# A change to a kernel

A Trainium2 kernel in raw Bass. Each change is traced through the code before it is run; then its result is given, and at the end why.

## The inputs

From the reference program:

~~~python
D_MODEL = 1024
BATCH = 1
SEQ = 128
DEPTH = 1
DEC_BATCH = 1
DEC_SEQ = 512
PAST_LEN = 128
GRID_W = 64
POS_BASE = 10000.0
CONV_K = 5
GDN_HEADS = 8
GDN_DK = 128
GDN_DV = 128
GDN_CHUNK = 64
SSD_HEADS = 32
SSD_P = 64
SSD_INNER = SSD_HEADS * SSD_P
SSD_GROUPS = 4
SSD_N = 128
SSD_CHUNK = 128
N_GROUPS = 4
EXPERTS_PER_GROUP = 8
N_EXPERTS = N_GROUPS * EXPERTS_PER_GROUP
TOP_K_IN_GROUP = 2
D_EXPERT = 256
DT_MIN = 0.001
DT_MAX = 0.1
EPS = 1e-6
ALPHA = (2.0 * DEPTH) ** 0.25
IN_SPLITS = (2 * GDN_HEADS * GDN_DK + GDN_HEADS * GDN_DV, GDN_HEADS * GDN_DV, 2 * GDN_HEADS, 2 * GDN_HEADS,
             SSD_INNER + 2 * SSD_GROUPS * SSD_N, SSD_INNER, 2 * SSD_HEADS, 2 * D_MODEL)
IN_COLS = sum(IN_SPLITS)
kernel_name = "bidir_gdn_ssd_hiermoe_prefix_dit"
~~~

The reference program's inputs, by name, type and shape:

~~~text
x_prompt: float32 [1, 128, 1024]
x_sample: float32 [1, 512, 1024]
state_gdn: float32 [1, 1, 2, 8, 128, 128]
state_ssd: float32 [1, 1, 2, 32, 64, 128]
c: float32 [1, 1024]
c_ctx: float32 [1024]
w_ada: float32 [1, 1024, 6144]
b_ada: float32 [1, 6144]
w_in: float32 [1, 1024, 11360]
gdn_conv_w: float32 [1, 5, 3072]
gdn_conv_b: float32 [1, 3072]
gdn_a_log: float32 [1, 2, 8]
gdn_dt_bias: float32 [1, 2, 8]
gdn_norm_w: float32 [1, 128]
w_gdn_out: float32 [1, 1024, 1024]
ssd_conv_w: float32 [1, 5, 3072]
ssd_conv_b: float32 [1, 3072]
ssd_a_log: float32 [1, 2, 32]
ssd_dt_bias: float32 [1, 2, 32]
ssd_d: float32 [1, 32]
ssd_norm_w: float32 [1, 2048]
w_ssd_out: float32 [1, 2048, 1024]
w_o: float32 [1, 1024, 1024]
ln1_g: float32 [1, 1024]
ln1_b: float32 [1, 1024]
w_router_group: float32 [1, 1024, 4]
b_router_group: float32 [1, 4]
w_router_expert: float32 [1, 1024, 32]
b_router_expert: float32 [1, 32]
w_exp_gate: float32 [1, 32, 1024, 256]
w_exp_up: float32 [1, 32, 1024, 256]
w_exp_down: float32 [1, 32, 256, 1024]
ln2_g: float32 [1, 1024]
ln2_b: float32 [1, 1024]
~~~

## The kernel

This version passes the check below. Parts that the changes do not touch are left out, as marked.

~~~python
from contextlib import ExitStack
import numpy as np
import concourse.bass as bass
from concourse import mybir
F32 = mybir.dt.float32
I32 = mybir.dt.int32
U32 = mybir.dt.uint32
ACT = mybir.ActivationFunctionType
ALU = mybir.AluOpType
AX = mybir.AxisListType
P = 128
SEQ, DEC = 128, 512
NT = (SEQ + DEC) // P
T = NT * P
D = 1024
KD = D // P
# ... lines 17 to 28 left out
NX = 32
XG, XE = 4, 8
# ... lines 31 to 34 left out
CW = PADW - 4
LAT = SEQ + 4
(C_ID, C_LE, C_GE, C_GT, C_LT, C_ONE, C_N1F, C_N1B) = range(8)
# ... lines 38 to 53 left out
SLOT = 64
QUART = 32
NFIX, NBIG, NMID = 6, 5, 11
NSMALL = NX - NFIX - NBIG - NMID
# ... lines 58 to 61 left out
NMORE = (2 * T + NSMALL * (SLOT - QUART - 1)) // SLOT
# ... lines 63 to 66 left out
NOWHERE = 1 << 20
(S_E, S_GRP, S_PAIR, S_MORE, S_KEY, S_STEP) = (0, NX, NX + XG, NX + XG + 2 * NT, NX + XG + 2 * NT + NMORE, 2 * NX + XG + 2 * NT + NMORE)
NSTEP = T // SLOT
# ... lines 70 to 73 left out
NCOL = S_ROW
# ... lines 75 to 81 left out
    last = np.concatenate([P * (1 + np.arange(NP)), np.arange(P)])
# ... lines 83 to 100 left out
class Steps:
    def __init__(self, eng, sem, base=0, held=False):
        self.eng, self.sem, self.base, self.n, self.held = eng, sem, base, 0, held
    def add(self, ins):
        ins.then_inc(self.sem, 1)
        self.n += 1
    def wait(self, back=0):
# ... lines 108 to 111 left out
    def link(self, ins):
        self.add(ins)
        self.wait()
# ... lines 115 to 118 left out
def build(nc, x_prompt, x_sample, state_gdn, state_ssd, c, c_ctx, w_ada, b_ada, w_in, gdn_conv_w, gdn_conv_b,
# ... lines 120 to 123 left out
    top = ExitStack()
    def sb(name, shape, dt=F32, where=None):
        return (where or top).enter_context(nc.sbuf_tensor(name, shape, dt))
    before = []
    def stage(fn, *args):
        stack, taken = ExitStack(), []
        def sem(name):
            taken.append(stack.enter_context(nc.semaphore(name)))
            return taken[-1]
# ... lines 133 to 142 left out
    sem = lambda name: top.enter_context(nc.semaphore(name))
    with top:
        bank = [top.enter_context(nc.psum_tensor(f"bank{i}", [P, 512], F32)) for i in range(8)]
        cst = sb("cst", [P, NC_, P])
        cols = sb("cols", [P, NCOL])
        half = sb("half", [P, 16])
        C = lambda n: cst[:, n, :]
# ... lines 150 to 156 left out
        with mix_stack:
# ... lines 158 to 187 left out
            with tail:
# ... lines 189 to 196 left out
                EW = KD * 2 * FX + FX // P * D
# ... lines 198 to 202 left out
                GU = KD * 2 * FX
                wgu = [gu_at(ap) for ap in (ring[:, 0:GU], ring[:, EW:EW + GU], kept[:, 0:GU], beside[:, :], shared[:, 0:GU], sixth[:, 0:GU])]
                wdn = [dn_at(ap) for ap in (ring[:, GU:EW], ring[:, EW + GU:2 * EW], kept[:, GU:EW], kept[:, EW:2 * EW - GU], shared[:, GU:EW], sixth[:, GU:EW])]
# ... lines 206 to 215 left out
def condition(nc, sb, sem, bank, cst, C, cols, hT, cT, modT, cwT, vecT, half, shared, first_in, x_prompt, x_sample, c,
# ... lines 217 to 221 left out
    with own:
        S = lambda name, shape, dt=F32: sb(name, shape, dt, own)
# ... lines 224 to 249 left out
        with nc.Block() as block:
# ... lines 251 to 272 left out
            def _(act):
# ... lines 274 to 285 left out
                act.dma_start(cols[:, :], small[:, 0:NCOL]).then_inc(cols_in, 16)
# ... lines 287 to 310 left out
            def _(dve):
# ... lines 312 to 319 left out
                def norm(t):
# ... lines 321 to 329 left out
                    dve.tensor_scalar(out=xn[:, t, :], in0=x[:, t, :], scalar1=mv[:, t, 0:1], scalar2=rstd[:, t:t + 1],
                                      op0=ALU.subtract, op1=ALU.mult).then_inc(xn_ready, 1)
# ... lines 332 to 406 left out
def statistics(nc, sb, sem, bank, cst, C, hT, ST, ws, bias, alog, shared, first_in, runs, rows_out, gruns, gates_out):
    own = ExitStack()
    with own:
        S = lambda name, shape, dt=F32: sb(name, shape, dt, own)
# ... lines 411 to 434 left out
        with nc.Block() as block:
# ... lines 436 to 467 left out
            def _(sp):
# ... lines 469 to 472 left out
                for d in range(2):
                    for row, t0, m in ((32 * d, 0, 3), (64 + 32 * d, 3, NT - 3)):
                        sp.dma_start(gruns[:, d, t0:t0 + m, :], gtab[row:row + GH, 0:m, :]).then_inc(gates_out, 16)
# ... lines 476 to 497 left out
            def _(dve):
                st = Steps(dve, own_dve)
                TT, TS = dve.tensor_tensor, dve.tensor_scalar
# ... lines 501 to 512 left out
                TS(out=flat(u), in0=flat(e), scalar1=1.0, scalar2=None, op0=ALU.add).then_inc(u_ready, 1)
# ... lines 514 to 529 left out
                TS(out=lnd[:, :, :], in0=z[:, :, 2 * GH:NST], scalar1=1e-37, scalar2=None, op0=ALU.max).then_inc(floor_ready, 1)
# ... lines 531 to 546 left out
def deltanet(nc, sb, sem, bank, cst, C, hT, ST, cwT, vecT, half, shared, gruns, gates_out, oT, levels, w_in, w_gdn_out, state_gdn, new_gdn, kept):
    own = ExitStack()
    with own:
        S = lambda name, shape, dt=F32: sb(name, shape, dt, own)
        NU = 2 * NT
# ... lines 552 to 574 left out
        X = kept[:, 8 * T:10 * T].rearrange("p (u n) -> p u n", u=NU)
# ... lines 576 to 584 left out
        both = S("gboth", [P, 2, NT, P])
# ... lines 586 to 597 left out
        KQB = ((0, 2), (2, 2), (4, 1))
# ... lines 599 to 616 left out
        with nc.Block() as block:
# ... lines 618 to 660 left out
            def _(pe):
# ... lines 662 to 708 left out
                def products(n, par, b):
                    t0, m = KQB[b]
# ... lines 711 to 919 left out
            def _(act):
# ... lines 921 to 958 left out
                def keep_att(n, par):
                    act.wait_ge(s["g_KQ"], 3 * n + 3)
                    for b, (t0, m) in enumerate(KQB):
                        act.copy(att[:, par, BW, t0:t0 + m, :], xdv(b).rearrange("p (t a n) -> p t a n", a=2, n=P)[:, :, 1, :]).then_inc(s["g_att"], 1)
# ... lines 963 to 1119 left out
            def _(dve):
                TT, TS, STT = dve.tensor_tensor, dve.tensor_scalar, dve.scalar_tensor_tensor
                st = Steps(dve, s["g_dve"])
                def begin(n, par):
# ... lines 1124 to 1130 left out
                    TS(out=neg[:, par, :, :], in0=cur[:, par, 1, :, :], scalar1=-1.0, scalar2=None, op0=ALU.mult).then_inc(s["g_cur"], 1)
                def convolve(n, j, first=False):
                    to, x = conv[:, j % 2, :], padded[:, j % 2, :]
                    for k in range(TAPS):
                        if k == 0:
# ... lines 1136 to 1140 left out
                            ins = TS(out=to, in0=x[:, 0:CW], scalar1=cw[:, 0, j:j + 1], scalar2=cb[:, j:j + 1], op0=ALU.mult, op1=ALU.add)
                        else:
                            ins = STT(out=to, in0=x[:, k:k + CW], scalar=cw[:, k, j:j + 1], in1=to, op0=ALU.mult, op1=ALU.add)
                        if k < TAPS - 1:
                            st.link(ins)
                        else:
                            ins.then_inc(s["g_conv"], 1)
# ... lines 1148 to 1153 left out
                def keep_sums(n, a):
                    dve.wait_ge(s["g_sumk" if a else "g_sumq"], n + 1)
                    at = 2 * P + a * NT
                    TS(out=ssum[:, a, :], in0=bank[7][:, at:at + NT], scalar1=EPS, scalar2=None, op0=ALU.add).then_inc(s["g_ssk" if a else "g_ssq"], 1)
# ... lines 1158 to 1173 left out
                def keep_M(n, d, b):
# ... lines 1175 to 1177 left out
                    t0, m = KQB[b]
# ... lines 1179 to 1193 left out
                def mask_X(h, l):
                    for g, (u0, m) in enumerate(GROUPS):
# ... lines 1196 to 1205 left out
                        ins = TT(out=X[:, u0:u0 + m, :], in0=tiles4(xdv(g)), in1=mask, op=ALU.mult)
                        if g < 2:
                            ins.then_inc(s["g_Xkept"], 1)
                        else:
                            st.link(ins)
                            TT(out=X[:, u0:u0 + m, :], in0=X[:, u0:u0 + m, :], in1=cst[:, C_ID:C_ID + 1, :].broadcast_to([P, m, P]), op=ALU.add).then_inc(s["g_Xkept"], 1)
# ... lines 1212 to 1220 left out
                def gated(h):
                    dve.wait_ge(s["g_oturn"], h + 1)
                    STT(out=oT[:, bass.ds(h, 1), SEQ - P:4 * P], in0=bank[6][:, :].unsqueeze(1), scalar=vecT[:, 48:49], in1=zg[:, 0:4 * P].unsqueeze(1), op0=ALU.mult, op1=ALU.mult)
                    STT(out=oT[:, bass.ds(h, 1), 4 * P:T], in0=bank[7][:, P:2 * P].unsqueeze(1), scalar=vecT[:, 48:49], in1=zg[:, 4 * P:T].unsqueeze(1), op0=ALU.mult, op1=ALU.mult).then_inc(s["g_head"], 1)
# ... lines 1225 to 1301 left out
                TS(out=pen[:, :, :], in0=cst[:, C_LE:C_GE + 1, :], scalar1=-1.0, scalar2=1e30, op0=ALU.add, op1=ALU.mult).then_inc(s["g_pen"], 1)
# ... lines 1303 to 1327 left out
def ssd(nc, sb, sem, bank, cst, C, hT, ST, cwT, vecT, half, shared, first_in, runs, rows_out, yT, w_in, ssd_d, state_ssd, new_ssd, kept):
    own = ExitStack()
    with own:
        S = lambda name, shape, dt=F32: sb(name, shape, dt, own)
# ... lines 1332 to 1334 left out
        NU = 2 * NT
        NR = 6
# ... lines 1337 to 1376 left out
        s_row = [sem(f"s_row{n}") for n in range(NR)]
# ... lines 1378 to 1383 left out
        with nc.Block() as block:
# ... lines 1385 to 1681 left out
            def _(dve):
                TT, TS, STT = dve.tensor_tensor, dve.tensor_scalar, dve.scalar_tensor_tensor
# ... lines 1684 to 1696 left out
                def convolve(g, n):
# ... lines 1698 to 1700 left out
                    for k in range(1, TAPS):
                        ins = STT(out=c3, in0=padded[:, n % 3, k:k + CW], scalar=cw[:, k, n:n + 1], in1=c3, op0=ALU.mult, op1=ALU.add)
                        if k < TAPS - 1:
                            st.link(ins)
                        else:
                            ins.then_inc(s["s_conv"], 1)
# ... lines 1707 to 1715 left out
                def decayed(g, t):
# ... lines 1717 to 1720 left out
                    TT(out=even, in0=even, in1=bank[CB][:, t % 2 * P:t % 2 * P + P].unsqueeze(1).broadcast_to([P, HG, P]), op=ALU.mult).then_inc(s["s_M"], 1)
# ... lines 1722 to 1734 left out
                def beyond(g, p):
                    dve.wait_ge(s["s_ykept"], 5 * g + p + 1)
                    for d, t in enumerate(CHAIN[p]):
                        TT(out=hv(tmp), in0=hv(bank[YOFF + d][:, :]), in1=cur[:, 1, t, d, :].unsqueeze(2).broadcast_to([P, HG, SP_]), op=ALU.mult).then_inc(s["s_yoffkept"], 1)
# ... lines 1739 to 1747 left out
                TS(out=pen[:, :, :], in0=cst[:, C_LE:C_GE + 1, :], scalar1=-1.0, scalar2=FAR_OFF, op0=ALU.add, op1=ALU.mult).then_inc(s["s_pen"], 1)
# ... lines 1749 to 1754 left out
                for g in range(SG):
# ... lines 1756 to 1776 left out
                    for t in range(NT):
                        TS(out=ysum[:, t, :], in0=ysum[:, t, :], scalar1=ysc[:, t:t + 1], scalar2=None, op0=ALU.mult).then_inc(s["s_yn"], 1)
# ... lines 1779 to 1782 left out
def skip(pool, s, TT, g, t, ysum, xt, dg, hv):
    TT(out=hv(ysum[:, t, :]), in0=hv(xt[:, t, :]), in1=dg[:, :].unsqueeze(2).broadcast_to([P, HG, SP_]), op=ALU.mult).then_inc(s["s_dx"], 1)
def merge(nc, sb, sem, bank, hT, oT, yT, ST, mT, shared, cT, ada, w_ada, b_ada, w_in, w_gdn_out, w_ssd_out, kept, wo, wo_in, w_o):
    own = ExitStack()
    with own:
        S = lambda name, shape, dt=F32: sb(name, shape, dt, own)
# ... lines 1789 to 1824 left out
        with nc.Block() as block:
# ... lines 1826 to 1861 left out
            def _(pool):
                TT = pool.tensor_tensor
                pool.memset(brow[:, :, :], 0.0).then_inc(b_blank, 1)
                def third(n, u):
                    _, b12, _, b22, _, _, _ = quarters(u)
                    pool.wait_ge(t_one, n + 1)
                    TT(out=b12, in0=b22, in1=b12, op=ALU.subtract).then_inc(t_three, 1)
                for u in range(NUNIT):
                    a11, a12, a21, a22 = weights(u)
                    pool.wait_ge(m_sum, u + 1)
                    TT(out=a21, in0=a11, in1=a21, op=ALU.subtract).then_inc(m_sum3, 1)
# ... lines 1873 to 1876 left out
            def _(pe):
# ... lines 1878 to 1884 left out
                for u in range(NUNIT):
                    a11, a12, s3, a22 = weights(u)
                    b11, t3, b21, b22, t1, t2, t4 = quarters(u)
# ... lines 1888 to 1936 left out
            def _(dve):
                TT, STT = dve.tensor_tensor, dve.scalar_tensor_tensor
                st = Steps(dve, own_dve)
                def add_weights(u):
# ... lines 1941 to 1947 left out
                    st.link(TT(out=s2, in0=s1, in1=a11, op=ALU.subtract))
                    TT(out=s4, in0=a12, in1=s2, op=ALU.subtract).then_inc(m_sum, 1)
                def turn(u):
                    b11, b12, b21, b22, t1, t2, t4 = quarters(u)
                    TT(out=t1, in0=b12, in1=b11, op=ALU.subtract).then_inc(t_one, 1)
                    dve.wait_ge(t_one, (0, NGATE, NO, NO + 1).index(u) + 1)
                    st.link(TT(out=t2, in0=b22, in1=t1, op=ALU.subtract))
                    TT(out=t4, in0=b21, in1=t2, op=ALU.subtract).then_inc(t_all, 1)
                def finish(u, n, t, a, b):
                    here = slice(HT * t, HT * (t + 1))
# ... lines 1958 to 2001 left out
def route(nc, sb, sem, bank, C, cols, small, xg, idxs, got, half, mT, ada, pos, x_prompt, x_sample, w_o, ln1_g, ln1_b, w_router_group,
          b_router_group, w_router_expert, b_router_expert, h2d, x1d, lists, yd, idx, slots, wts, more, order, wgu, wdn, sixth, wo, wo_in, pt, w_exp_gate, w_exp_up, w_exp_down):
    own = ExitStack()
    with own:
        S = lambda name, shape, dt=F32: sb(name, shape, dt, own)
        NR = XG + NX
        wr = S("wr", [P, KD, NR])
        br = S("br", [P, NR])
# ... lines 2010 to 2020 left out
        h2 = S("h2", [P, 2, D])
        h2T = S("h2T", [P, KD, P])
        lo = S("lo", [P, NT, NR])
        gmax = S("gmax", [P, NT, 1])
        gsh = S("gsh", [P, NT, XG])
        gex = S("gex", [P, NT, XG])
        gsum = S("gsum", [P, NT, 1])
        eq = S("eq", [P, NT, XG])
        rank = S("rank", [P, NT, 1])
        les = S("les", [P, NT, XE])
        top = S("top8", [P, NT, 8])
        topi = S("topi", [P, NT, 8], U32)
        eid = S("eid", [P, NT, 2])
        gidx = S("gidx", [P, NT, 1])
        dif = S("dif", [P, NT, 1])
        tex = S("tex", [P, NT, 1])
        oh = g1[:, :, :].rearrange("p a n -> p (a n)")[:, 2 * NT * P:2 * NT * (P + NX)].rearrange("p (a t e) -> p a t e", a=2, t=NT)
        both = S("both", [P, NT, NX])
# ... lines 2039 to 2043 left out
        nmore = S("nmore", [P, NX])
        upto = S("upto", [P, NX])
        far = S("far", [P, NX])
        spare = sc2[:, :, :].rearrange("p a n -> p (a n)")
        past = spare[:, 0:NT * NX].rearrange("p (t e) -> p t e", t=NT)
        later = spare[:, NT * NX:(NT + NMORE) * NX].rearrange("p (m e) -> p m e", e=NX)
        steps = spare[:, (NT + NMORE) * NX:(NT + NMORE + NSTEP) * NX].rearrange("p (e a) -> p e a", e=NX)
        lsel = spare[:, (NT + NMORE + NSTEP) * NX:(2 * NT + NMORE + NSTEP) * NX].rearrange("p (t g e) -> p t g e", t=NT, g=XG)
        rks, knee, ends2 = (spare[:, (NT + NMORE + NSTEP + 2 * a) * NX:(NT + NMORE + NSTEP + 2 * a + 2) * NX].rearrange("p (a e) -> p a e", a=2) for a in range(3))
        key = S("key", [P, NX])
# ... lines 2054 to 2060 stand in the diff
        at_place = g1[:, :, :].rearrange("p a n -> p (a n)")[:, 0:2 * NT * P].rearrange("p (a n) -> p a n", n=P)
        xp_in, xs_in, wr_in, pos_in = (sem(n) for n in ("r_xp", "r_xs", "r_wr", "r_pos"))
        row_in = [sem("r_row0"), sem("r_row1")]
# ... lines 2064 to 2071 stand in the diff
        xg_blank = sem("r_xgblank")
        rows = lambda ap: ap.partition_broadcast(P)
        with nc.Block() as block:
            @block.sync
            def _(sp):
                sp.dma_start(x[:, 0, :], x_prompt[0]).then_inc(xp_in, 16)
                for cond in range(2):
                    sp.dma_start(g1[:, cond, :], rows(ada[cond, 2 * D:3 * D])).then_inc(row_in[cond], 16)
                    if cond == 0:
                        sp.dma_start(lg[:, :], rows(ln1_g[0])).then_inc(row_in[cond], 16)
# ... lines 2082 to 2085 left out
                        sp.dma_start(x[:, 1:NT, :], x_sample[0].rearrange("(t p) n -> p t n", p=P)).then_inc(xs_in, 16)
                        sp.dma_start(pt[:, :, :], pos.rearrange("(t p) n -> p t n", p=P)).then_inc(pos_in, 16)
                sp.dma_start(wr[:, :, 0:XG], w_router_group[0].rearrange("(k p) n -> p k n", p=P)).then_inc(wr_in, 16)
                sp.dma_start(wr[:, :, XG:NR], w_router_expert[0].rearrange("(k p) n -> p k n", p=P)).then_inc(wr_in, 16)
                sp.dma_start(br[:, 0:XG], rows(b_router_group[0])).then_inc(wr_in, 16)
                sp.dma_start(br[:, XG:NR], rows(b_router_expert[0])).then_inc(wr_in, 16)
                sp.dma_start(ends[:, :], small[:, S_ROW:S_PLACE + P]).then_inc(ends_in, 16)
                for e in range(2):
                    load_expert(sp, e, wgu[e], wdn[e], w_exp_gate, w_exp_up, w_exp_down, we_in)
# ... lines 2095 to 2112 stand in the diff
                sp.wait_ge(h2_out[1], 16 * 2)
            @block.scalar
            def _(act):
                for t in range(NT):
                    act.wait_ge(h2_turned, t + 1)
                    if t > 0:
                        act.wait_ge(logits, t)
# ... lines 2120 to 2128 stand in the diff
                def mix(t):
                    if t >= 2:
                        pe.wait_ge(sq_kept, t - 1)
                    for h in range(2):
                        for k in range(KD):
                            last = pe.matmul(bank[2 * (t % 2) + h][:, :], mT[:, k, t * P:(t + 1) * P], wo[:, k, h * 512:(h + 1) * 512], start=(k == 0), stop=(k == KD - 1))
                    last.then_inc(mixed, 1)
                def router(t):
                    pe.wait_ge(h2_ready, t + 1)
                    if t > 0:
                        pe.wait_ge(h2_kept, t)
                    for k in range(KD):
                        last = pe.transpose(bank[4 + k // 4][:, k % 4 * P:k % 4 * P + P], h2[:, t % 2, k * P:(k + 1) * P], C(C_ID))
                    last.then_inc(h2_turned, 1)
# ... lines 2143 to 2152 stand in the diff
                for t in range(NT):
                    if t + 2 < NT:
# ... lines 2155 to 2166 stand in the diff
                    last = pe.matmul(bank[4][:, 0:NP], at_place[:, a, :], of_row[:, a, :], start=(a == 0), stop=(a == 2 * NT - 1))
# ... lines 2168 to 2174 stand in the diff
                        pool.wait_ge(ve_ready, 2 * t + n + 1)
                        pool.tensor_tensor(out=rs[:, n, t:t + 1], in0=ve[:, n, t:t + 1], in1=half[:, 0:1], op=ALU.pow).then_inc(rs_ready, 1)
                pool.wait_ge(h2_out[0], 16 * 3)
                pool.wait_ge(h2_out[1], 16 * 2)
                for p in range(2):
                    pool.wait_ge(taken, 1)
                    pool.wait_ge(xg_blank, 1)
                    pool.indirect_dma_start(out=xg[:, p, :], out_offset=None, in_=h2d,
                                            in_offset=bass.IndirectOffsetOnAxis(ap=idx[:, LISTED[p]:LISTED[p] + 1], axis=0),
                                            bounds_check=2 * T - 1, oob_is_err=False).then_inc(got[p], 16)
            @block.vector
            def _(dve):
                st = Steps(dve, own_dve)
                TT, TS, STT = dve.tensor_tensor, dve.tensor_scalar, dve.scalar_tensor_tensor
                cst_one = C(C_ONE)[:, 0:NX]
                def begin(cond):
                    dve.wait_ge(row_in[cond], 80 - 32 * cond)
                    st.add(TS(out=g1[:, cond, :], in0=g1[:, cond, :], scalar1=0.5, scalar2=None, op0=ALU.mult))
                    st.add(TS(out=sc2[:, cond, :], in0=sc2[:, cond, :], scalar1=1.0, scalar2=None, op0=ALU.add))
# ... lines 2194 to 2196 left out
                def norm(t, n, scale, shift, to):
# ... lines 2198 to 2200 left out
                    TS(out=ve[:, n, t:t + 1], in0=mv[:, 1:2], scalar1=EPS, scalar2=None, op0=ALU.add).then_inc(ve_ready, 1)
                    st.link(STT(out=tmp[:, :], in0=x[:, t, :], scalar=mv[:, 0:1], in1=scale, op0=ALU.subtract, op1=ALU.mult))
                    dve.wait_ge(rs_ready, 2 * t + n + 1)
                    return STT(out=to, in0=tmp[:, :], scalar=rs[:, n, t:t + 1], in1=shift, op0=ALU.mult, op1=ALU.add)
                for t in range(NT):
# ... lines 2206 to 2213 left out
                    if t == NT - 1:
                        dve.engine_nop().then_inc(pos_used, 1)
                    dve.wait_ge(mixed, t + 1)
                    if t > 0:
                        dve.wait_ge(h2_ready, t)
                    for h in range(2):
                        ins = TT(out=tmp[:, h * 512:(h + 1) * 512], in0=bank[2 * (t % 2) + h][:, :], in1=g1[:, cond, h * 512:(h + 1) * 512], op=ALU.mult)
                    ins.then_inc(sq_kept, 1)
                    dve.wait_ge(sq_kept, t + 1)
# ... lines 2223 to 2269 stand in the diff
                st.link(TS(out=wts[:, :, 0:1], in0=tex[:, :, :], scalar1=1.0, scalar2=2.0, op0=ALU.add, op1=ALU.mult))
                st.link(TT(out=wts[:, :, 0:1], in0=wts[:, :, 0:1], in1=gsum[:, :, :], op=ALU.mult))
                st.link(dve.reciprocal(wts[:, :, 0:1], wts[:, :, 0:1]))
                st.link(TT(out=wts[:, :, 1:2], in0=wts[:, :, 0:1], in1=tex[:, :, :], op=ALU.mult))
                dve.wait_ge(counted, 1)
                count = bank[7][:, NT * NX:(NT + 1) * NX]
                pairs_of = lambda t: t[:, :, :].rearrange("p k n -> p (k n)").rearrange("p (a b) -> p a b", b=NX)
                above = pairs_of(h2T)
                st.link(TT(out=key[:, :], in0=count, in1=cols[:, S_KEY:S_KEY + NX], op=ALU.add))
                st.link(TT(out=above, in0=key[:, :].unsqueeze(1).broadcast_to([P, NX, NX]), in1=key[:, :].unsqueeze(2).broadcast_to([P, NX, NX]), op=ALU.is_gt))
                st.link(dve.tensor_reduce(out=rk[:, :].unsqueeze(2), in_=above, axis=AX.X, op=ALU.add))
                st.add(dve.tensor_copy(rks[:, 0, :], rk[:, :]))
                st.link(TS(out=rks[:, 1, :], in0=rk[:, :], scalar1=1.0, scalar2=None, op0=ALU.add))
                st.add(TS(out=knee[:, :, :], in0=rks[:, :, :], scalar1=float(R_SMALL), scalar2=float(R_FIX), op0=ALU.max, op1=ALU.min))
                st.link(STT(out=ends2[:, :, :], in0=rks[:, :, :], scalar=float(NBIG), in1=rks[:, :, :], op0=ALU.min, op1=ALU.add))
                st.link(STT(out=ends2[:, :, :], in0=knee[:, :, :], scalar=-0.5, in1=ends2[:, :, :], op0=ALU.mult, op1=ALU.add))
                st.link(TS(out=ends2[:, :, :], in0=ends2[:, :, :], scalar1=float(SLOT), scalar2=float(R_SMALL * QUART), op0=ALU.mult, op1=ALU.add))
                first = ends2[:, 0, :]
                st.link(TT(out=cap[:, :], in0=ends2[:, 1, :], in1=first, op=ALU.subtract))
                st.link(TT(out=far[:, :], in0=count, in1=cap[:, :], op=ALU.subtract))
                st.link(TT(out=steps[:, :, :], in0=far[:, :].unsqueeze(2).broadcast_to([P, NX, NSTEP]), in1=cols[:, S_STEP:S_STEP + NSTEP].unsqueeze(1).broadcast_to([P, NX, NSTEP]), op=ALU.is_gt))
                st.link(dve.tensor_reduce(out=nmore[:, :].unsqueeze(2), in_=steps[:, :, :], axis=AX.X, op=ALU.add))
                st.link(dve.tensor_tensor_scan(out=upto[:, :], data0=cst_one, data1=nmore[:, :], initial=0.0, op0=ALU.mult, op1=ALU.add))
                st.link(TT(out=far[:, :], in0=upto[:, :], in1=nmore[:, :], op=ALU.subtract))
                st.link(TS(out=far[:, :], in0=far[:, :], scalar1=float(SLOT), scalar2=float(NP * P), op0=ALU.mult, op1=ALU.add))
                st.link(TT(out=far[:, :], in0=far[:, :], in1=cap[:, :], op=ALU.subtract))
                st.link(TT(out=far[:, :], in0=far[:, :], in1=first, op=ALU.subtract))
                places = bank[7][:, 0:NT * NX].rearrange("p (t e) -> p t e", e=NX)
                over_t = lambda one: one.unsqueeze(1).broadcast_to([P, NT, NX])
# ... lines 2299 to 2302 left out
                for n in range(2):
                    ins = TT(out=pick[:, n, :, :], in0=oh[:, n, :, :], in1=place[:, :, :], op=ALU.mult)
                st.link(ins)
                st.link(dve.tensor_reduce(out=slotf[:, :, :, :], in_=pick[:, :, :, :], axis=AX.X, op=ALU.add))
                flat = slotf[:, :, :, :].rearrange("p n t a -> p (n t a)")
                dve.wait_ge(ends_in, 16)
                st.link(TT(out=over[:, :, :], in0=flat.unsqueeze(2).broadcast_to([P, 2 * NT, NP]), in1=ends[:, 0:NP].unsqueeze(1).broadcast_to([P, 2 * NT, NP]), op=ALU.is_ge))
                st.link(dve.tensor_reduce(out=rowf[:, :].unsqueeze(2), in_=over[:, :, :], axis=AX.X, op=ALU.add))
                st.link(STT(out=inrow[:, :], in0=rowf[:, :], scalar=-float(P), in1=flat, op0=ALU.mult, op1=ALU.add))
                TT(out=at_place, in0=ends[:, NP:NP + P].unsqueeze(1).broadcast_to([P, 2 * NT, P]),
                   in1=inrow[:, :].unsqueeze(2).broadcast_to([P, 2 * NT, P]), op=ALU.is_equal).then_inc(placed, 1)
                st.link(TT(out=of_row[:, :, :], in0=cols[:, S_E:S_E + NP].unsqueeze(1).broadcast_to([P, 2 * NT, NP]),
                           in1=rowf[:, :].unsqueeze(2).broadcast_to([P, 2 * NT, NP]), op=ALU.is_equal))
                pair = cols[:, S_PAIR:S_PAIR + 2 * NT].unsqueeze(2).broadcast_to([P, 2 * NT, NP])
                STT(out=of_row[:, :, :], in0=pair, scalar=1.0, in1=of_row[:, :, :], op0=ALU.add, op1=ALU.mult).then_inc(placed, 1)
                st.link(TT(out=later[:, :, :], in0=upto[:, :].unsqueeze(1).broadcast_to([P, NMORE, NX]),
                           in1=cols[:, S_MORE:S_MORE + NMORE].unsqueeze(2).broadcast_to([P, NMORE, NX]), op=ALU.is_le))
                st.link(dve.tensor_reduce(out=whose[:, 0:NMORE].unsqueeze(2), in_=later[:, :, :], axis=AX.X, op=ALU.add))
                st.link(dve.tensor_copy(whose[:, NMORE:NMORE + 1], upto[:, NX - 1:NX]))
                st.link(dve.tensor_copy(more[:, :], whose[:, :]))
                st.link(dve.tensor_copy(slots[:, :, :], slotf[:, :, :, 0].rearrange("p n t -> p t n")))
                st.link(TT(out=above, in0=rk[:, :].unsqueeze(1).broadcast_to([P, NX, NX]), in1=cols[:, S_E:S_E + NX].unsqueeze(2).broadcast_to([P, NX, NX]), op=ALU.is_equal))
                st.link(TT(out=above, in0=above, in1=cols[:, S_E:S_E + NX].unsqueeze(1).broadcast_to([P, NX, NX]), op=ALU.mult))
                dve.wait_ge(listed, 1)
                empty = spare[:, 0:NP]
                st.link(TS(out=empty, in0=bank[4][:, 0:NP], scalar1=0.0, scalar2=float(NOWHERE), op0=ALU.is_equal, op1=ALU.mult))
                STT(out=idx[:, :], in0=bank[4][:, 0:NP], scalar=-1.0, in1=empty, op0=ALU.add, op1=ALU.add).then_inc(taken, 1)
                st.link(dve.tensor_reduce(out=key[:, :].unsqueeze(2), in_=above, axis=AX.X, op=ALU.add))
                st.link(dve.tensor_copy(order[:, :], key[:, :]))
def load_expert(eng, e, wgu, wdn, w_exp_gate, w_exp_up, w_exp_down, signal):
    for to, w in ((wgu[:, :, 0, :], w_exp_gate), (wgu[:, :, 1, :], w_exp_up), (wdn[:, :, :], w_exp_down)):
        one = w[0, bass.ds(e, 1), :, :].rearrange("a d f -> (a d) f")
        eng.dma_start(to, one.rearrange("(p k) f -> p k f", p=P)).then_inc(signal, 16)
def experts(nc, sb, sem, bank, C, cols, slots, xg, idxs, got, idx, more, order, lists, h2d, yd, w_exp_gate, w_exp_up, w_exp_down, wgu, wdn,
            x1, g2, lg2, lb2, x1d, ada, ln2_g, ln2_b):
    own = ExitStack()
    with own:
        S = lambda name, shape, dt=F32: sb(name, shape, dt, own)
        NF = FX // P
        NB = len(wgu)
# ... lines 2343 to 2377 left out
        def sides(p):
            return tuple((slice(o, o + CAP[r]), SLOT_OF[at]) for at, (r, o) in zip(AT[p], SIDES[LISTED[p]]))
# ... lines 2380 to 2398 left out
        with nc.Block() as block:
            @block.sync
            def _(sp):
# ... lines 2402 to 2404 left out
                def load_gu(n):
                    e = expert(n)
                    one = lambda w: rows_of(w, e)
                    if FREED[n] is not None:
                        sp.wait_ge(gu_done, FREED[n] + 1)
                    sp.dma_start(wgu[SLOT_OF[n]][:, :, 0, :], one(w_exp_gate)).then_inc(gu_in[SLOT_OF[n]], 16)
                    sp.dma_start(wgu[SLOT_OF[n]][:, :, 1, :], one(w_exp_up)).then_inc(gu_in[SLOT_OF[n]], 16)
                def load_dn(n):
# ... lines 2413 to 2415 left out
                    sp.dma_start(wdn[SLOT_OF[n]], rows_of(w_exp_down, e)).then_inc(dn_in[SLOT_OF[n]], 16)
# ... lines 2417 to 2431 left out
            def _(pool):
# ... lines 2433 to 2436 left out
                for p in range(2, NP + 4):
# ... lines 2438 to 2446 left out
                    if p == 3:
                        for t in range(NT):
                            for n in range(2):
                                pool.indirect_dma_start(out=lists, out_offset=bass.IndirectOffsetOnAxis(ap=slots[:, t, n:n + 1], axis=0),
                                                        in_=cols[:, S_PAIR + n * NT + t:S_PAIR + n * NT + t + 1], in_offset=None).then_inc(scattered, 16)
# ... lines 2452 to 2551 left out
        with nc.Block() as block:
# ... lines 2553 to 2558 left out
            def pool_body(pool, n, at):
# ... lines 2560 to 2562 left out
                pool.indirect_dma_start(out=xg[0:H, 0, :], out_offset=None, in_=h2d,
                                        in_offset=bass.IndirectOffsetOnAxis(ap=idxs[0:H, 0:1], axis=0), bounds_check=2 * T - 1, oob_is_err=False).then_inc(o_x, 16)
# ... lines 2565 to 2568 left out
            def pe_body(pe, n, at):
# ... lines 2570 to 2573 left out
                gate_up(pe, 0, ((slice(0, H), 0),)).then_inc(o_gu, 1)
# ... lines 2575 to 2577 left out
                down(pe, ((slice(0, H), 0),)).then_inc(o_dn, 1)
# ... lines 2579 to 2588 left out
            def dve_body(dve, n, at):
# ... lines 2590 to 2594 left out
                dve.tensor_scalar(out=prompt[0:H, NP:NP + 1], in0=idf[0:H, :], scalar1=float(2 * SEQ), scalar2=None, op0=ALU.is_lt).then_inc(o_p, 1)
# ... lines 2596 to 2608 left out
def combine(nc, sb, sem, bank, C, ring, half, wts, yd, x1, lg, lb, y_prompt, y_sample):
    own = ExitStack()
    with own:
        S = lambda name, shape, dt=F32: sb(name, shape, dt, own)
# ... lines 2613 to 2623 left out
        with nc.Block() as block:
# ... lines 2625 to 2667 left out
            def _(dve):
                st = Steps(dve, own_dve)
                TT, TS = dve.tensor_tensor, dve.tensor_scalar
                TS(out=keep[:, :], in0=C(C_ID), scalar1=ALPHA, scalar2=None, op0=ALU.mult).then_inc(keep_ready, 1)
                TT(out=weigh[:, :, :], in0=C(C_ID).unsqueeze(1).broadcast_to([P, 2 * NT, P]),
                   in1=wts[:, :, :].rearrange("p t n -> p (t n)").unsqueeze(2).broadcast_to([P, 2 * NT, P]), op=ALU.mult).then_inc(weigh_ready, 1)
                def front(t):
# ... lines 2675 to 2678 left out
                    TS(out=ve[:, t:t + 1], in0=mv[:, t, 1:2], scalar1=EPS, scalar2=None, op0=ALU.add).then_inc(ve_ready, 1)
                def shift(t):
                    dve.wait_ge(rs_ready, t + 1)
                    TS(out=nb[:, t:t + 1], in0=mv[:, t, 0:1], scalar1=rs[:, t:t + 1], scalar2=-1.0, op0=ALU.mult, op1=ALU.mult).then_inc(nb_ready, 1)
# ... lines 2683 to 2719 left out
~~~

## The check

Each version is built for the chip and then run in the instruction-level simulator with its race detector on. The run must end, and the outputs must be finite and agree with the reference within bounds. A version can fail by a data race, a semaphore race, a deadlock, NaN or inf, wrong values, a read of memory that it has not written, or a refusal by the build. The simulator fills memory that was never written with NaN and refuses most reads of bytes that still belong to an earlier tile.

## Change 1, to the kernel above

~~~diff
--- before.py
+++ after.py
@@ -2054,7 +2054,9 @@
         rk = S("rk", [P, NX])
         cap = S("cap", [P, NX])
         whose = S("whose", [P, NMORE + 1])
-        nowhere = h2[:, 1, 0:D // 4]
+        nowhere = S("nowhere", [P, NMORE])
+        lo_bank = lambda t0, t1: bank[7][:, 0:NR] if t0 == NT - 1 else bank[6][:, t0 * NR:t1 * NR]
+        cum = spare[:, (2 * NT + NMORE + NSTEP + 6) * NX:(3 * NT + 1 + NMORE + NSTEP + 6) * NX].rearrange("p (t e) -> p t e", e=NX)
         ends = S("ends", [P, NP + P])
         rowf = S("rowf", [P, 2 * NT])
         inrow = S("inrow", [P, 2 * NT])
@@ -2064,8 +2066,8 @@
         mixed, x1_done, ve_ready, rs_ready, h2_ready, x1_out = (sem(n) for n in (
             "r_mixed", "r_x1", "r_ve", "r_rs", "r_h2", "r_x1out"))
         h2_out = [sem("r_h2out0"), sem("r_h2out1")]
-        h2_turned, h2_kept, logits, lo_kept, z_out, gs_ready, gex_ready, dif_ready, tex_ready = (sem(n) for n in (
-            "r_turned", "r_kept", "r_logits", "r_lokept", "r_zout", "r_gs", "r_gex", "r_dif", "r_tex"))
+        h2_turned, h2_kept, logits, z_out, gs_ready, gex_ready, dif_ready, tex_ready = (sem(n) for n in (
+            "r_turned", "r_kept", "r_logits", "r_zout", "r_gs", "r_gex", "r_dif", "r_tex"))
         both_ready, counted, placed, listed, taken, own_dve, sq_kept = (sem(n) for n in (
             "r_both", "r_counted", "r_placed", "r_listed", "r_taken", "r_dve", "r_free"))
         nowhere_ready, we_in, pos_used, ends_in = sem("r_nowhere"), sem("r_we"), sem("r_posused"), sem("r_ends")
@@ -2095,18 +2097,18 @@
                 sp.wait_ge(nowhere_ready, 1)
                 sp.dma_start(lists[NP * P:NPLACE, :].rearrange("(p n) a -> p (n a)", p=SLOT), nowhere[0:SLOT, 0:NMORE]).then_inc(z_out, 16)
                 for t in range(NT):
+                    if t == NT - 1:
+                        sp.wait_ge(mixed, NT)
+                        sp.wait_ge(pos_used, 1)
+                        for e in range(2, NFIX - 1):
+                            load_expert(sp, e, wgu[e], wdn[e], w_exp_gate, w_exp_up, w_exp_down, we_in)
                     sp.wait_ge(x1_done, t + 1)
                     sp.dma_start(x1d[t * P:(t + 1) * P, :], x[:, t, :]).then_inc(x1_out, 16)
                     sp.wait_ge(h2_ready, t + 1)
                     sp.dma_start(h2d[2 * t * P:2 * (t + 1) * P, :].rearrange("(p a) n -> p a n", a=2),
                                  h2[:, t % 2, :].unsqueeze(1).broadcast_to([P, 2, D])).then_inc(h2_out[t % 2], 16)
-                    if t == NT - 1:
-                        sp.wait_ge(mixed, NT)
-                        sp.wait_ge(pos_used, 1)
-                        for e in range(2, NFIX):
-                            if e == NFIX - 1:
-                                sp.wait_ge(x1_out, 16 * NT)
-                            load_expert(sp, e, wgu[e], wdn[e], w_exp_gate, w_exp_up, w_exp_down, we_in)
+                sp.wait_ge(x1_out, 16 * NT)
+                load_expert(sp, NFIX - 1, wgu[NFIX - 1], wdn[NFIX - 1], w_exp_gate, w_exp_up, w_exp_down, we_in)
                 sp.wait_ge(we_in, 48 * NFIX)
                 sp.wait_ge(z_out, 16)
                 sp.wait_ge(h2_out[0], 16 * 3)
@@ -2120,9 +2122,9 @@
                     for h in range(2):
                         last = act.copy(h2T[:, 4 * h:4 * h + 4, :], bank[4 + h][:, :].rearrange("p (k n) -> p k n", n=P))
                     last.then_inc(h2_kept, 1)
-                act.wait_ge(gs_ready, 1)
+                act.wait_ge(gs_ready, 2)
                 act.activation(gex[:, :, :], gsh[:, :, :], ACT.Exp).then_inc(gex_ready, 1)
-                act.wait_ge(dif_ready, 1)
+                act.wait_ge(dif_ready, 2)
                 act.activation(tex[:, :, :], dif[:, :, :], ACT.Exp).then_inc(tex_ready, 1)
             @block.tensor
             def _(pe):
@@ -2143,10 +2145,8 @@
                     pe.wait_ge(h2_kept, t + 1)
                     if t == 0:
                         pe.wait_ge(wr_in, 64)
-                    else:
-                        pe.wait_ge(lo_kept, t)
                     for k in range(KD):
-                        last = pe.matmul(bank[6][:, 0:NR], h2T[:, k, :], wr[:, k, :], start=(k == 0), stop=(k == KD - 1))
+                        last = pe.matmul(lo_bank(t, t + 1), h2T[:, k, :], wr[:, k, :], start=(k == 0), stop=(k == KD - 1))
                     last.then_inc(logits, 1)
                 mix(0)
                 mix(1)
@@ -2155,12 +2155,8 @@
                         mix(t + 2)
                     router(t)
                 pe.wait_ge(both_ready, 1)
-                for t in range(NT):
-                    for e in range(t):
-                        pe.matmul(bank[7][:, t * NX:(t + 1) * NX], C(C_ONE), both[:, e, :], start=(e == 0), stop=False)
-                    pe.matmul(bank[7][:, t * NX:(t + 1) * NX], C(C_LT), both[:, t, :], start=(t == 0), stop=True)
-                for t in range(NT):
-                    last = pe.matmul(bank[7][:, NT * NX:(NT + 1) * NX], C(C_ONE), both[:, t, :], start=(t == 0), stop=(t == NT - 1))
+                pe.matmul(bank[7][:, 0:(NT + 1) * NX], C(C_ONE), cum[:, :, :].rearrange("p t e -> p (t e)"), start=True, stop=False, skip_group_check=True)
+                last = pe.matmul(bank[7][:, 0:NT * NX], C(C_LT), both[:, :, :].rearrange("p t e -> p (t e)"), start=False, stop=True, skip_group_check=True)
                 last.then_inc(counted, 1)
                 pe.wait_ge(placed, 2)
                 for a in range(2 * NT):
@@ -2168,7 +2164,7 @@
                 last.then_inc(listed, 1)
             @block.gpsimd
             def _(pool):
-                pool.memset(nowhere, float(NOWHERE)).then_inc(nowhere_ready, 1)
+                pool.memset(nowhere[:, :], float(NOWHERE)).then_inc(nowhere_ready, 1)
                 pool.memset(xg[:, :, :], 0.0).then_inc(xg_blank, 1)
                 for t in range(NT):
                     for n in range(2):
@@ -2223,47 +2219,53 @@
                     st.link(STT(out=x[:, t, :], in0=x[:, t, :], scalar=ALPHA, in1=tmp[:, :], op0=ALU.mult, op1=ALU.add))
                     norm(t, 0, lg[:, :], lb[:, :], x[:, t, :]).then_inc(x1_done, 1)
                     dve.wait_ge(x1_done, t + 1)
-                    if t == 1:
-                        dve.wait_ge(z_out, 16)
                     if t >= 2:
                         dve.wait_ge(h2_out[t % 2], 16 * (t // 2))
                         dve.wait_ge(h2_turned, t - 1)
                     norm(t, 1, sc2[:, cond, :], sh2[:, cond, :], h2[:, t % 2, :]).then_inc(h2_ready, 1)
-                    if t > 0:
-                        dve.wait_ge(logits, t)
-                        TT(out=lo[:, t - 1, :], in0=bank[6][:, 0:NR], in1=br[:, :], op=ALU.add).then_inc(lo_kept, 1)
-                dve.wait_ge(logits, NT)
-                TT(out=lo[:, NT - 1, :], in0=bank[6][:, 0:NR], in1=br[:, :], op=ALU.add).then_inc(lo_kept, 1)
-                dve.wait_ge(lo_kept, NT)
-                st.link(dve.tensor_reduce(out=gmax[:, :, :], in_=lo[:, :, 0:XG], axis=AX.X, op=ALU.max))
-                TT(out=gsh[:, :, :], in0=lo[:, :, 0:XG], in1=gmax[:, :, :].broadcast_to([P, NT, XG]), op=ALU.subtract).then_inc(gs_ready, 1)
-                st.link(TT(out=eq[:, :, :], in0=lo[:, :, 0:XG], in1=gmax[:, :, :].broadcast_to([P, NT, XG]), op=ALU.is_equal))
-                grp = cols[:, S_GRP:S_GRP + XG].unsqueeze(1).broadcast_to([P, NT, XG])
-                st.link(TT(out=eq[:, :, :], in0=eq[:, :, :], in1=grp, op=ALU.mult))
-                st.link(dve.tensor_reduce(out=rank[:, :, :], in_=eq[:, :, :], axis=AX.X, op=ALU.max))
-                st.link(TT(out=eq[:, :, :], in0=grp, in1=rank[:, :, :].broadcast_to([P, NT, XG]), op=ALU.is_equal))
-                st.link(TS(out=gidx[:, :, :], in0=rank[:, :, :], scalar1=-float(XE), scalar2=float(XE * XG), op0=ALU.mult, op1=ALU.add))
-                for t in range(NT):
-                    ins = TT(out=lsel[:, t, :, :], in0=lo[:, t, XG:NR].rearrange("p (g e) -> p g e", g=XG),
-                             in1=eq[:, t, :].unsqueeze(2).broadcast_to([P, XG, XE]), op=ALU.mult)
-                st.link(ins)
-                for t in range(NT):
-                    ins = dve.tensor_reduce(out=les[:, t, :], in_=lsel[:, t, :, :].rearrange("p g e -> p e g"), axis=AX.X, op=ALU.add)
-                st.link(ins)
-                for t in range(NT):
-                    ins = dve.max(top[:, t, :], les[:, t, :])
-                st.link(ins)
-                for t in range(NT):
-                    ins = dve.max_index(topi[:, t, :], top[:, t, :], les[:, t, :])
-                st.link(ins)
-                TT(out=dif[:, :, :], in0=top[:, :, 1:2], in1=top[:, :, 0:1], op=ALU.subtract).then_inc(dif_ready, 1)
-                st.link(dve.tensor_copy(eid[:, :, :], topi[:, :, 0:2]))
-                st.link(TT(out=eid[:, :, :], in0=eid[:, :, :], in1=gidx[:, :, :].broadcast_to([P, NT, 2]), op=ALU.add))
-                for n in range(2):
-                    ins = TT(out=oh[:, n, :, :], in0=cols[:, S_E:S_E + NX].unsqueeze(1).broadcast_to([P, NT, NX]),
-                             in1=eid[:, :, n:n + 1].broadcast_to([P, NT, NX]), op=ALU.is_equal)
-                st.link(ins)
-                TT(out=both[:, :, :], in0=oh[:, 0, :, :], in1=oh[:, 1, :, :], op=ALU.add).then_inc(both_ready, 1)
+                grp_of = lambda m: cols[:, S_GRP:S_GRP + XG].unsqueeze(1).broadcast_to([P, m, XG])
+                def choose(t0, t1):
+                    m, at = t1 - t0, slice(t0, t1)
+                    over_g = lambda one: one[:, at, :].broadcast_to([P, m, XG])
+                    dve.wait_ge(logits, t1)
+                    st.link(TT(out=lo[:, at, :], in0=lo_bank(t0, t1).rearrange("p (t n) -> p t n", n=NR),
+                               in1=br[:, :].unsqueeze(1).broadcast_to([P, m, NR]), op=ALU.add))
+                    st.link(dve.tensor_reduce(out=gmax[:, at, :], in_=lo[:, at, 0:XG], axis=AX.X, op=ALU.max))
+                    TT(out=gsh[:, at, :], in0=lo[:, at, 0:XG], in1=over_g(gmax), op=ALU.subtract).then_inc(gs_ready, 1)
+                    st.link(TT(out=eq[:, at, :], in0=lo[:, at, 0:XG], in1=over_g(gmax), op=ALU.is_equal))
+                    st.link(TT(out=eq[:, at, :], in0=eq[:, at, :], in1=grp_of(m), op=ALU.mult))
+                    st.link(dve.tensor_reduce(out=rank[:, at, :], in_=eq[:, at, :], axis=AX.X, op=ALU.max))
+                    st.link(TT(out=eq[:, at, :], in0=grp_of(m), in1=over_g(rank), op=ALU.is_equal))
+                    st.link(TS(out=gidx[:, at, :], in0=rank[:, at, :], scalar1=-float(XE), scalar2=float(XE * XG), op0=ALU.mult, op1=ALU.add))
+                    for t in range(t0, t1):
+                        ins = TT(out=lsel[:, t, :, :], in0=lo[:, t, XG:NR].rearrange("p (g e) -> p g e", g=XG),
+                                 in1=eq[:, t, :].unsqueeze(2).broadcast_to([P, XG, XE]), op=ALU.mult)
+                    st.link(ins)
+                    for t in range(t0, t1):
+                        ins = dve.tensor_reduce(out=les[:, t, :], in_=lsel[:, t, :, :].rearrange("p g e -> p e g"), axis=AX.X, op=ALU.add)
+                    st.link(ins)
+                    for t in range(t0, t1):
+                        ins = dve.max(top[:, t, :], les[:, t, :])
+                    st.link(ins)
+                    for t in range(t0, t1):
+                        ins = dve.max_index(topi[:, t, :], top[:, t, :], les[:, t, :])
+                    st.link(ins)
+                    TT(out=dif[:, at, :], in0=top[:, at, 1:2], in1=top[:, at, 0:1], op=ALU.subtract).then_inc(dif_ready, 1)
+                    st.link(dve.tensor_copy(eid[:, at, :], topi[:, at, 0:2]))
+                    st.link(TT(out=eid[:, at, :], in0=eid[:, at, :], in1=gidx[:, at, :].broadcast_to([P, m, 2]), op=ALU.add))
+                    for n in range(2):
+                        ins = TT(out=oh[:, n, at, :], in0=cols[:, S_E:S_E + NX].unsqueeze(1).broadcast_to([P, m, NX]),
+                                 in1=eid[:, at, n:n + 1].broadcast_to([P, m, NX]), op=ALU.is_equal)
+                    st.link(ins)
+                    st.link(TT(out=both[:, at, :], in0=oh[:, 0, at, :], in1=oh[:, 1, at, :], op=ALU.add))
+                    for t in range(t0, t1):
+                        ins = TT(out=cum[:, t + 1, :], in0=cum[:, t, :], in1=both[:, t, :], op=ALU.add)
+                        if t < NT - 1:
+                            st.link(ins)
+                    return ins
+                st.link(dve.memset(cum[:, 0, :], 0.0))
+                choose(0, NT - 1)
+                choose(NT - 1, NT).then_inc(both_ready, 1)
                 dve.wait_ge(gex_ready, 1)
                 dve.wait_ge(tex_ready, 1)
                 st.link(dve.tensor_reduce(out=gsum[:, :, :], in_=gex[:, :, :], axis=AX.X, op=ALU.add))
~~~

### Trace

**Step 1: hunks in order.**
- 2054: `nowhere` becomes its own `[P, NMORE]` buffer. `lo_bank` gives bank 6 columns for tiles 0 to 3 and bank 7 for the last. `cum` is a new view in `spare` (over `sc2`).
- 2064: semaphore `lo_kept` goes.
- 2095: SP loads experts 2 to 4 at the top of trip NT-1, expert 5 after the loop.
- 2120: ACT waits for `gs_ready` and `dif_ready` at 2.
- 2143: PE writes logits to `lo_bank` and drops its `lo_kept` wait.
- 2155: counting becomes two matmuls on bank 7.
- 2168: memset of `nowhere[:, :]`.
- 2223: the DVE `z_out` and per-tile `logits` waits go. `choose(t0, t1)` runs for tiles 0 to 3, then tile 4, and builds `cum`.

**Step 2: sizes and overlap.** NT = 5, T = 640, NSTEP = 10 and NSMALL = 32-6-5-11 = 10. NMORE = (1280 + 10*31)//64 = 24. `cum` starts at (10+24+10+6)*32 = 1600 and ends at 56*32 = 1792. It holds 192 elements, which is [6, 32], inside the 2048 of `sc2`. Neighbours in units of 32: `past` 0-5, `later` 5-29, `steps` 29-39, `lsel` 39-44, `rks`/`knee`/`ends2` 39-45. Units 50-56 are free.

**Step 3: does `cum` overwrite a live `sc2`?** Columns 1600-1791 are in `sc2[:, 1, :]`. The last reader is the first STT of `norm(4, 1, sc2...)`, wrapped in `st.link`, so DVE waits for it before `dve.memset(cum[:, 0, :], 0.0)`. The final STT of that norm reads `tmp`, `rs` and `sh2`, and none of these is in `spare` by name. `oh` lies in `g1` columns 1280-1599; the last `g1` read is followed by `dve.wait_ge(sq_kept, 5)`. Both are ordered.

**Step 4: `nowhere`.** The pool writes all 24 columns and SP waits on `nowhere_ready`. The DMA reads `[0:64, 0:24]`, all written. The DVE `z_out` wait guarded only `h2[:, 1]`, which no longer holds these bytes, and SP still waits for `z_out` at the end. Growth is 96 bytes per partition; the total cannot be formed from the printed lines.

**Step 5: PE logits.** NR = 36. Tile 0 writes bank 6 columns 0:36, tile 2 writes 72:108, tile 3 writes 108:144, tile 4 writes bank 7 columns 0:36. Could tile 1's `start=(k == 0)` damage tile 0? The Trainium skill's PSUM page says that a first matmul clears bits over the bank, not data. Tile 0's sum is already finished, and nothing is added to it again. All 144 columns keep their values.

**Step 6: bank conflicts after `lo_kept` went.** DVE reads bank 6 only in `choose(0, 4)`, after `logits` reaches 4. PE then writes banks 4, 5 and 7 for tile 4, never 6. In `choose(4, 5)` DVE reads bank 7 after `logits` = 5. PE's next bank 7 write follows `pe.wait_ge(both_ready, 1)`, whose increment comes after that linked read. No pair meets.

**Step 7: what else did the per-tile `logits` wait order?** Take tile 2: `h2[:, 0]` is rewritten after `h2_out[0]` ≥ 16 and `h2_turned` ≥ 1, which are the store and transpose of tile 0. For tile 4 they are 32 and 3. `tmp` is guarded by `dve.wait_ge(h2_ready, t)`. `h2T` is guarded on ACT by `logits` ≥ t. `mv` is read by the TS that raises `ve_ready`; the pool's answer `rs_ready` is waited for within the same norm. `br` is reached through PE's `wr_in` ≥ 64 and then `logits`. Nothing is left open.

**Step 8: `choose` by hand.** For (0, 4): m = 4, `lo_bank(0, 4)` is bank 6 `0:144`, seen as [P, 4, 36], and `br` is broadcast to that. Only in0 is in PSUM. For (4, 5): the view is [P, 1, 36]. Each producer of a later input is linked: `lo`, `gmax`, `eq`, `rank`, `gidx`, the last of each loop, `eid`, `oh`, `both`. Does linking only the last of a loop suffice? The PSUM page gives VectorE's queue as strict FIFO; the last one's completion therefore follows the others.

**Step 9: semaphore counts.** `gs_ready` and `dif_ready` rise once per call, to 2, and ACT waits for 2, so it reads all five tiles. `both_ready` rises once, on the returned ADD. ACT reaches these waits after its copy loop, which needs `logits` 4, with no dependence on `choose`. No cycle arises.

**Step 10: `cum`.** `cum[0]` = 0. For t = 0..3, `cum[t+1]` = `cum[t]` + `both[t]`, each linked. The second call writes `cum[5]` from `cum[4]` and `both[4]`, unlinked but carrying `both_ready`. No instruction carries two increments: the t < 4 ones use the link, and the first call's return value is ignored.

**Step 11: counting.** The first matmul gives, in block t, the column sums of all tiles before t, and in block 5 the total. The second adds `C(C_LT)` times `both` on columns 0:160 with `start=False`; the first matmul set those bits, so it accumulates. The old loops gave ones·Σ_{e<t} `both[e]` + LT·`both[t]` and a total: the same integers. Does the missing `stop` on columns 160:192 matter? The skill says the last-matmul flag has no effect on hardware, and both calls carry `skip_group_check=True`. How the builder treats that keyword is not printed. Width 192 fits a bank, and `count` still reads 160:192 after `counted`.

**Step 12: SP's moved loads.** Trip 4 waits for `mixed` ≥ 5 and `pos_used` ≥ 1 before loading experts 2, 3 and 4 into kept, beside and shared. The x1_done 5 and h2_ready 5 waits no longer precede them. Could route's data there still be in use? Route receives `mT`, `wo`, `pt` and `sixth`. `mixed` = 5 ends the PE reads of `mT` and `wo`, and `pos_used` is raised after the `pt` add. Its `S` buffers come from its own stack. Lines 2010 to 2020 and the addition of `pt` are left out, so the aliasing is not fully visible. Expert 5 still follows h2_ready 5 and x1_out 80.

**Step 13: can SP hang there?** `mixed` = 5 needs mix(4), which PE issues at t = 2 after `sq_kept` ≥ 3. DVE tile 4 needs `h2_out[0]` ≥ 32, issued by SP on trips 0 and 2, before the new wait. `pos_used` comes before anything from SP's trip 4. `we_in` totals 6*48 = 288 = `48 * NFIX`. No hang.

**Step 14: weighing.** No fault is found in the printed lines. The riskiest new access is the early load of experts 2 to 4, closed by `sp.wait_ge(mixed, NT)` and `sp.wait_ge(pos_used, 1)` as far as the names show. Next is `cum` over `sc2`, closed by the link in `norm` and by columns 1600-1791 being free. The version is expected to pass, with some risk in the omitted aliasing.

Verdict before the run: it passes the check (chance of passing: 87 in 100).

### Result

The version passed the check. It also gave the right result on a Trainium2 chip.

## Why change 1 passed

A near version failed with a data race:

~~~text
PsumBankConflict: PSUM bank conflict (core 0): PE WRITE(bank6) and the earlier DVE READ(bank6) both use PSUM bank 6, partitions 0-31, and nothing orders them: the earlier instruction is DVE instruction #1864 and engine PE is only synchronized with DVE instructions through #1862.
Prior Instruction I-14812 : DVE TensorTensor wait:S[r_logits]>=4 out=[dt.float32@lo_set:[[180, 128], [1, 144]]] in=[dt.float32@bank6_set:[[512, 128], [1, 144]], dt.float32@br_set:[[36, 128], [0, 4], [1, 36]]] op=AluOpType.add  update:S[r_dve]++1
[cut]
~~~

From that version to this one:

~~~diff
--- before.py
+++ after.py
@@ -2056,4 +2056,5 @@
         whose = S("whose", [P, NMORE + 1])
         nowhere = S("nowhere", [P, NMORE])
+        lo_bank = lambda t0, t1: bank[7][:, 0:NR] if t0 == NT - 1 else bank[6][:, t0 * NR:t1 * NR]
         cum = spare[:, (2 * NT + NMORE + NSTEP + 6) * NX:(3 * NT + 1 + NMORE + NSTEP + 6) * NX].rearrange("p (t e) -> p t e", e=NX)
         ends = S("ends", [P, NP + P])
@@ -2146,5 +2147,5 @@
                         pe.wait_ge(wr_in, 64)
                     for k in range(KD):
-                        last = pe.matmul(bank[6][:, t * NR:(t + 1) * NR], h2T[:, k, :], wr[:, k, :], start=(k == 0), stop=(k == KD - 1))
+                        last = pe.matmul(lo_bank(t, t + 1), h2T[:, k, :], wr[:, k, :], start=(k == 0), stop=(k == KD - 1))
                     last.then_inc(logits, 1)
                 mix(0)
@@ -2228,5 +2229,5 @@
                     over_g = lambda one: one[:, at, :].broadcast_to([P, m, XG])
                     dve.wait_ge(logits, t1)
-                    st.link(TT(out=lo[:, at, :], in0=bank[6][:, t0 * NR:t1 * NR].rearrange("p (t n) -> p t n", n=NR),
+                    st.link(TT(out=lo[:, at, :], in0=lo_bank(t0, t1).rearrange("p (t n) -> p t n", n=NR),
                                in1=br[:, :].unsqueeze(1).broadcast_to([P, m, NR]), op=ALU.add))
                     st.link(dve.tensor_reduce(out=gmax[:, at, :], in_=lo[:, at, 0:XG], axis=AX.X, op=ALU.max))
~~~

The easiest place to break was the DVE read of logits for tiles 0 to 3 beside the PE's logits matmuls for tile 4. The DVE issues `norm(4, 1, ...)` with `h2_ready`, then `choose(0, NT - 1)`, which waits only for `logits` at 4. The same `h2_ready` lets PE run `router(4)`, and after `h2_kept` at 5 it writes the last logits. The removed `lo_kept` wait used to hold PE back there.

`lo_bank` now closes this: it sends tile 4 to `bank[7][:, 0:NR]`, while the DVE reads `bank[6]` columns 0:144. Bank 7 is next written by the counting matmul, behind `pe.wait_ge(both_ready, 1)`, whose increment follows the linked bank 7 read.

The near version used `bank[6][:, t * NR:(t + 1) * NR]` for every tile. Its message names DVE #1864, waiting on `r_logits` at 4 and reading [1, 144] of bank 6, with PE synchronized only through #1862. The PE instruction is cut; it is likely a tile 4 logits matmul, in columns 144:180. Disjoint columns do not help: the rule, from the message and the Trainium skill's PSUM page alike, goes by bank and 32-partition quadrant, not by address.

The trace in hindsight. The forecast was right. Step 6 decided it: it put the DVE read on bank 6 after `logits` reaches 4, the PE write for tile 4 on bank 7, and the next bank 7 write behind `both_ready`. That is the conflict the near version shows. The pass settles for the simulator the doubts left in step 4 (space), step 11 (how the builder takes `skip_group_check=True`) and step 12 (early loads of experts 2 to 4). Step 12 rested partly on left-out lines for aliasing, and step 11 on a treatment of `skip_group_check=True` that is not printed. The correct chip run agrees; it does not by itself prove the order of the early loads.

To carry over. When a change removes the wait between a PSUM reader and the next matmul and gives each tile its own columns, check whether a later tile's matmul can run during the batched read; if it can, it needs another bank or 32-partition quadrant, or a wait, since disjoint columns of one bank and quadrant still collide.
